# A change to a kernel

A Trainium2 kernel in raw Bass. Each change is traced through the code before it is run; then its result is given, and at the end why.

## The inputs

From the reference program:

~~~python
D_MODEL = 1024
BATCH = 1
SEQ = 128
DEPTH = 2
DEC_BATCH = 1
DEC_SEQ = 512
PAST_LEN = 128
GRID_W = 64
POS_BASE = 10000.0
EPS = 1e-6
A_HEADS = 4
A_DK = 128
A_DV = 128
A_DIM = A_HEADS * A_DV
SHORT_CONV = 7
CHUNK = 64
B_CH = D_MODEL // 2
B_CONV = 31
MIX_WIDTH = A_DIM + B_CH
P_AB = 4 * A_DIM + 4 * A_HEADS + 2 * B_CH
C_GROUPS = 8
PEER_HEADS = 8
PEER_KEYS = 128
PEER_N = PEER_KEYS * PEER_KEYS
PEER_DK = 128
PEER_TOPK = 16
PEER_BLOCK = 128
kernel_name = 'hybrid_deltanet_conformer_fnet_peer_diffusion_step'
F32 = jnp.float32
_drawn_inputs = setup_inputs
def setup_inputs(seed: int = 0) -> dict:
    key = jax.random.key(seed)
    ks = jax.random.split(key, 32)
    ne = (DEPTH + 1) // 2
    no = DEPTH // 2
    nrm = lambda i, shape, scale: jax.random.normal(ks[i], shape, F32) * scale
    dt = jnp.exp(jax.random.uniform(ks[12], (ne, 2, A_HEADS), F32, math.log(1e-3), math.log(0.1)))
    return {
        'x_prompt': nrm(0, (BATCH, SEQ, D_MODEL), 1.0),
        'x_sample': nrm(1, (DEC_BATCH, DEC_SEQ, D_MODEL), 1.0),
        'state_delta': nrm(2, (DEC_BATCH, ne, 2, A_HEADS, A_DK, A_DV), 0.1),
        'c': nrm(3, (DEC_BATCH, D_MODEL), 1.0),
        'c_ctx': nrm(4, (D_MODEL,), 1.0),
        'ada_w': nrm(5, (DEPTH, D_MODEL, 6 * D_MODEL), 0.5 * D_MODEL ** -0.5),
        'ada_b': nrm(6, (DEPTH, 6 * D_MODEL), 0.02),
        'norm1_g': 1.0 + nrm(7, (DEPTH, D_MODEL), 0.02),
        'norm2_g': 1.0 + nrm(8, (DEPTH, D_MODEL), 0.02),
        'w_in_ab': nrm(9, (ne, D_MODEL, P_AB), D_MODEL ** -0.5),
        'conv_qkv_w': nrm(10, (ne, SHORT_CONV, 3 * A_DIM), SHORT_CONV ** -0.5),
        'a_log': jnp.log(jax.random.uniform(ks[11], (ne, 2, A_HEADS), F32, 1.0, 16.0)),
        'dt_bias': dt + jnp.log(-jnp.expm1(-dt)),
        'delta_norm_g': 1.0 + nrm(13, (ne, A_DV), 0.02),
        'conf_dw_w': nrm(14, (ne, B_CONV, B_CH), B_CONV ** -0.5),
        'conf_dw_b': nrm(15, (ne, B_CH), 0.02),
        'conf_ln_g': 1.0 + nrm(16, (ne, B_CH), 0.02),
        'conf_ln_b': nrm(17, (ne, B_CH), 0.02),
        'w_out_ab': nrm(18, (ne, MIX_WIDTH, D_MODEL), MIX_WIDTH ** -0.5),
        'w_out_c': nrm(19, (no, D_MODEL, D_MODEL), D_MODEL ** -0.5),
        'peer_wq': nrm(20, (DEPTH, D_MODEL, PEER_HEADS * 2 * PEER_DK), D_MODEL ** -0.5),
        'peer_k1': nrm(21, (DEPTH, PEER_HEADS, PEER_KEYS, PEER_DK), PEER_DK ** -0.5),
        'peer_k2': nrm(22, (DEPTH, PEER_HEADS, PEER_KEYS, PEER_DK), PEER_DK ** -0.5),
        'peer_u': nrm(23, (DEPTH, PEER_N, D_MODEL), D_MODEL ** -0.5),
        'peer_v': nrm(24, (DEPTH, PEER_N, D_MODEL), 0.5),
        'final_norm_g': 1.0 + nrm(25, (D_MODEL,), 0.02),
    }
def setup_inputs(seed=0):
    import zlib
    import numpy as np
    out = dict(_drawn_inputs(seed))
    spreads = {}
    factors = {'state_delta': 5.589,
     'norm2_g': 19.276,
     'delta_norm_g': 75.809,
     'conf_dw_b': 5.543,
     'conf_ln_g': 74.504,
     'conf_ln_b': 75.687,
     'final_norm_g': 23.697}
    for name, (base, spread) in spreads.items():
        noise = np.random.default_rng([zlib.crc32(name.encode()), seed]).standard_normal(out[name].shape)
        drawn = base * np.exp(spread * noise) if base else spread * noise
        out[name] = jnp.asarray(drawn.astype(out[name].dtype))
    for name, factor in factors.items():
        out[name] = (out[name] * factor).astype(out[name].dtype)
    return out
~~~

## The kernel

This version passes the check below. Parts that the changes do not touch are left out, as marked.

~~~python
from contextlib import ExitStack
import numpy as np
import concourse.bass as bass
from concourse import mybir
F32 = mybir.dt.float32
F32R = mybir.dt.float32r
U32 = mybir.dt.uint32
ALU = mybir.AluOpType
ACT = mybir.ActivationFunctionType
AX = mybir.AxisListType
P = 128
D = 1024
NC = D // P
S_CTX, S_DEC = 128, 512
T = S_CTX + S_DEC
TILES = T // P
SEGS = ((0, S_CTX), (S_CTX, T))
HALF = T // 2
# ... lines 19 to 21 left out
HEADS = 4
DK = 128
TAPS_A = 7
TAPS_B = 31
PAD_A = TAPS_A // 2
PAD_B = TAPS_B // 2
LEN_A = T + 3 * PAD_A
LEN_B = T + 3 * PAD_B
B_CH = D // 2
# ... lines 31 to 37 left out
class Sems:
    def __init__(self, nc, stage):
        self.nc, self.stage, self.taken = nc, stage, []
# ... lines 41 to 43 left out
    def close(self):
        self.nc.clear_and_free_semaphores(self.taken)
        self.nc.all_engine_barrier()
class Steps:
    def __init__(self, eng, sem):
        self.eng, self.sem, self.n = eng, sem, 0
    def done(self, ins):
        ins.then_inc(self.sem, 1)
# ... lines 52 to 58 left out
class LoopSteps(Steps):
    def __init__(self, eng, sem, t, per):
        super().__init__(eng, sem)
        self.t, self.per = t, per
    def wait(self, n=None):
        self.eng.wait_ge(self.sem, self.t * self.per + (self.n if n is None else n))
    def close(self):
        assert self.n == self.per, self.n
def hold(eng, sem, value):
    eng.wait_ge(sem, value)
    eng.nop(nofuse=True)
def load_stage(nc, m, d):
    sm = Sems(nc, "load")
    loaded, added = sm("loaded"), sm("added")
    with nc.sbuf_tensor("pos", [P, NC, S_DEC], F32) as pos:
        with nc.Block() as block:
            @block.sync
            def _(sp):
                for dst, src in ((m["xT"], d["xT"]), (m["mats"], d["mats"]), (m["gains"], d["gains"]),
                                 (pos, d["pos"])):
                    sp.dma_start(dst[:], src).then_inc(loaded, 16)
            @block.vector
            def _(dve):
                dve.wait_ge(loaded, 64)
                for c in range(NC):
                    x = m["xT"][:, c, S_CTX:T]
                    nc.vector.tensor_tensor(x, x, pos[:, c, :], ALU.add).then_inc(added, 1)
                nc.vector.memset(m["ones"][:], 1.0).then_inc(added, 1)
                dve.wait_ge(added, NC + 1)
    sm.close()
SLAB = 512
SLABS = 6 * D // SLAB
WINDOW = 2 * (2 * SLABS - 1)
class Modulation:
    def __init__(self, nc, sm, es, m, d, l, first, count):
        self.nc, self.m, self.d, self.l, self.first, self.count = nc, m, d, l, first, count
        self.full, self.used = ([sm(f"slab_{x}{j}") for j in range(2)] for x in ("full", "used"))
        self.rows_ready, self.turned, self.steps = sm("rows_ready"), sm("mod_turned"), sm("mod_steps")
        self.slab = es.enter_context(nc.sbuf_tensor(f"slab{l}{first}", [P, 2, NC, SLAB], F32))
        self.rows = es.enter_context(nc.sbuf_tensor(f"modrows{l}{first}", [P, SLAB], F32))
        self.sums = es.enter_context(nc.psum_tensor(f"modsums{l}{first}", [P, SLAB], F32))
        self.mod_ps = es.enter_context(nc.psum_tensor(f"modps{l}{first}", [P, SLAB // P, 2 * count], F32))
    def load(self, sp):
        for n in range(self.count):
# ... lines 103 to 110 stand in the diff
                mm = self.nc.tensor.matmul(self.sums[0:2 * self.count, :], self.m["window"][:, c, w0:w0 + 2 * self.count],
                                           self.slab[:, n % 2, c, :], start=n == 0 and c == 0, stop=n == self.count - 1 and c == NC - 1)
            mm.then_inc(self.used[n % 2], 1)
    def take_rows(self, act):
        for s in self.used:
            act.wait_ge(s, self.count // 2)
        self.nc.scalar.copy(self.rows[0:2 * self.count, :], self.sums[0:2 * self.count, :]).then_inc(self.rows_ready, 1)
    def turn(self, pe):
        k = 2 * self.count
        pe.wait_ge(self.rows_ready, 1)
        for b in range(SLAB // P):
            mm = self.nc.tensor.transpose(self.mod_ps[:, b, :], self.rows[0:k, b * P:(b + 1) * P], self.m["mats"][0:k, IDENT, 0:k])
        mm.then_inc(self.turned, 1)
    def finish(self, dve):
        m, l, b = self.m, self.l, SLAB // P
        st = Steps(dve, self.steps)
        dve.wait_ge(self.turned, 1)
        cols = slice(b * self.first, b * (self.first + self.count))
        st.link(self.nc.vector.tensor_tensor(
            m["mod"][:, l].rearrange("p a c k -> p (a c) k")[:, cols].rearrange("p (n b) k -> p b n k", b=b),
            self.mod_ps[:].rearrange("p b (n k) -> p b n k", k=2),
            m["adab"][:, l, cols].rearrange("p (n b) -> p b n", b=b).unsqueeze(3).to_broadcast([P, b, self.count, 2]), ALU.add))
        parts = range(self.first * SLAB // D, (self.first + self.count) * SLAB // D)
        for n in range(2):
            if 1 + 3 * n in parts:
                st.link(self.nc.vector.scalar_tensor_tensor(
                    out=m["amul"][:, l, n], in0=m["mod"][:, l, 1 + 3 * n], scalar=1.0,
                    in1=m["gains"][:, 2 * l + n, :].unsqueeze(2).to_broadcast([P, NC, 2]), op0=ALU.add, op1=ALU.mult))
def ada_stage(nc, m, d):
    sm = Sems(nc, "ada")
    cond_full, cleared, cond_ready = sm("cond_full"), sm("cleared"), sm("cond_ready")
    with ExitStack() as es:
        cond = es.enter_context(nc.sbuf_tensor("cond", [P, NC, 2], F32))
        mod = Modulation(nc, sm, es, m, d, 0, 0, 2 * D // SLAB)
# ... lines 145 to 151 left out
        def _(act):
            act.wait_ge(cond_full, 32)
            act.wait_ge(cleared, 1)
            nc.scalar.activation(m["window"][:, :, WINDOW // 2 - 1:WINDOW // 2 + 1], cond[:], ACT.Silu).then_inc(cond_ready, 1)
# ... lines 156 to 166 left out
def sum_of_squares(nc, pe, ones, sq, sq_ready, sq_used, psums, n):
    for c in range(n):
        pe.wait_ge(sq_ready, c + 1)
        for (a, b), ps in zip(SEGS, psums):
            mm = nc.tensor.matmul(ps[:, 0:b - a], ones[:], sq[:, c % 2, a:b], start=c == 0, stop=c == n - 1)
        mm.then_inc(sq_used, 1)
def norm_stage(nc, m, tag, mul, add, out):
    sm = Sems(nc, tag)
    sq_ready, sq_used, var_ready, std_ready, steps = (sm(x) for x in ("sq_ready", "sq_used", "var_ready", "std_ready", "steps"))
# ... lines 176 to 178 left out
    with nc.sbuf_tensor(tag + "sq", [P, 2, T], F32) as sq, nc.sbuf_tensor(tag + "var", [P, T], F32) as var, \
            nc.sbuf_tensor(tag + "rstd", [P, T], F32) as rstd, nc.sbuf_tensor(tag + "xn", [P, 2, T], F32) as xn, \
            nc.sbuf_tensor(tag + "h", [P, 2, T], F32) as h, \
            nc.psum_tensor(tag + "ssA", [P, 128], F32) as ssA, nc.psum_tensor(tag + "ssB", [P, 512], F32) as ssB:
        with nc.Block() as block:
            @block.scalar
            def _(act):
                for c in range(NC):
                    if c >= 2:
                        act.wait_ge(sq_used, c - 1)
                    nc.scalar.activation(sq[:, c % 2, :], xT[:, c, :], ACT.Square).then_inc(sq_ready, 1)
                act.wait_ge(var_ready, 2)
                nc.scalar.activation(rstd[:], var[:], ACT.Sqrt).then_inc(std_ready, 1)
# ... lines 192 to 199 left out
            def _(dve):
                st = Steps(dve, steps)
                dve.wait_ge(sq_used, NC)
                for (a, b), ps in zip(SEGS, (ssA, ssB)):
                    nc.vector.tensor_scalar(var[:, a:b], ps[:, 0:b - a], 1.0 / D, EPS, ALU.mult, ALU.add).then_inc(var_ready, 1)
                dve.wait_ge(std_ready, 1)
                st.link(nc.vector.reciprocal(var[:], rstd[:]))
                for c in range(NC):
# ... lines 208 to 210 left out
                    for k, (a, b) in enumerate(SEGS):
                        nc.vector.tensor_scalar(h[:, c % 2, a:b], xn[:, c % 2, a:b], mul(c, k), add(c, k),
                                                ALU.mult, ALU.add if add(c, k) is not None else ALU.bypass).then_inc(h_ready, 1)
# ... lines 214 to 232 left out
def run_ahead(eng, n_it, prepare, take):
    prepare(0, 0)
    with eng.Fori(0, n_it - 1) as i:
# ... lines 236 to 238 left out
        take(i, 1)
    prepare(n_it - 1, 1)
    take(n_it - 1, 0)
    take(n_it - 1, 1)
def block_products(nc, ps, j, whi, wlo, hi, lo, beside=()):
    beside, gap = list(beside), 2 * NC * 3 // max(len(beside), 1)
    for k in range(2):
        for c in range(NC):
            for n, (x, y) in enumerate(((whi, hi), (whi, lo), (wlo, hi))):
                if beside and ((k * NC + c) * 3 + n) % gap == gap - 1:
                    beside.pop(0)()
                mm = nc.tensor.matmul(ps[:, k, 0:HALF], x[:, j, c * P:(c + 1) * P], y[:, c, k * HALF:(k + 1) * HALF],
                                      start=c == 0 and n == 0, stop=c == NC - 1 and n == 2)
# ... lines 252 to 263 stand in the diff
        psums = (ps0, ps1)
        def take(eng, i, j):
            eng.wait_ge(mm_done[j], i + 2)
            if store is not None:
                eng.wait_ge(stored[j], (i + 1) * 16)
            eng.nop(nofuse=True)
            evacuate(i * 2 + j, j, psums[j]).then_inc(evac_done[j], 1)
            if store is not None:
                hold(eng, evac_done[j], i + 2)
                buf, dram = store
                eng.dma_start(dram[bass.ds(i * 2 + j, 1)].rearrange("o p n -> p (o n)"), buf[:, j]).then_inc(stored[j], 16)
        with nc.Block() as block:
            @block.sync
            def _(sp):
# ... lines 278 to 283 stand in the diff
                        sp.dma_start(raw[:, j], w_dram[bass.ds(i * 2 + j, 1)].rearrange("o p n -> p (o n)")).then_inc(raw_full[j], 16)
            @block.scalar
            def _(act):
                def split_hi(i, j):
                    act.wait_ge(raw_full[j], (i + 1) * 16)
                    act.wait_ge(mm_done[j], i + 1)
                    nc.scalar.copy(whi[:, j, :], raw[:, j, :]).then_inc(hi_done[j], 1)
                if on_act:
                    run_ahead(act, n_it, split_hi, lambda i, j: take(act, i, j))
                    for x in stored or ():
                        act.wait_ge(x, 16 * (n_it + 1))
                else:
                    with act.Fori(0, n_it) as i:
                        for j in range(2):
                            split_hi(i, j)
            @block.vector
            def _(dve):
                def split_lo(i, j):
# ... lines 302 to 310 stand in the diff
            def _(pe):
                with pe.Fori(0, n_it) as i:
                    for j in range(2):
                        pe.wait_ge(split[j], i + 2)
                        pe.wait_ge(evac_done[j], i + 1)
                        block_products(nc, psums[j], j, whi, wlo, hi, lo).then_inc(mm_done[j], 1)
    sm.close()
def copy_out(nc, dst, first=0):
    def evacuate(n, j, ps):
        return nc.scalar.copy(halves(dst[:, bass.ds(n + first, 1), :].rearrange("p o t -> p (o t)")), ps[:, :, 0:HALF])
    return evacuate
def add_to_x(nc, m, gate):
    def evacuate(n, j, ps):
        for half, a, b, k in PIECES:
            x = m["xT"][:, bass.ds(n, 1), a:b].rearrange("p o t -> p (o t)")
            g = gate[:, bass.ds(n, 1), k:k + 1].rearrange("p o t -> p (o t)")
# ... lines 327 to 336 left out
def experts_in_stage(nc, m, tag, d, l, hi, lo, q_dram, a_dram, g_dram):
    sm = Sems(nc, tag)
# ... lines 339 to 342 left out
        sm(x) for x in ("keys_full", "q_full", "scored", "s_taken", "steps", "exp_ready", "exp_done", "ready", "turned",
                        "t_taken", "g_stored"))
    USES = TILE_BLOCKS // 2
    REST = P - TILES * TILE_BLOCKS
    with ExitStack() as es:
        sb = lambda n, shape, dt=F32: es.enter_context(nc.sbuf_tensor(tag + n, shape, dt))
        raw = sb("raw", [P, 2, D])
# ... lines 350 to 373 left out
        def _(sp):
# ... lines 375 to 377 left out
            def load(t, b):
                j = b % 2
                hold(sp, split[j], t * USES + (b // 2 + 1))
                sp.dma_start(raw[:, j], d["u"][l][bass.ds(t * TILE_BLOCKS + b, 1)].rearrange("o p n -> p (o n)")).then_inc(raw_full[j], 16)
            with sp.Fori(0, TILES) as t:
                load(t, 0)
                hold(sp, scored, t + 1)
                sp.dma_start(qt[:], q_dram[:, :, bass.ds(t * P, P)].rearrange("h p t -> p h t")).then_inc(q_full, 16)
# ... lines 386 to 390 left out
        def _(pe):
# ... lines 392 to 399 left out
            def products(t, b):
                j = b % 2
                pe.wait_ge(split[j], t * USES + (b // 2 + 2))
                pe.wait_ge(evac_done[j], t * USES + (b // 2 + 1))
                block_products(nc, psums[j], j, whi, wlo, hi, lo, [lambda q=q: quad(t, q) for q in quads(b)]).then_inc(mm_done[j], 1)
# ... lines 405 to 424 left out
        def _(act):
            def split_hi(t, b):
# ... lines 427 to 429 left out
                nc.scalar.copy(whi[:, j, :], raw[:, j, :]).then_inc(hi_done[j], 1)
            def take(t, b):
# ... lines 432 to 434 left out
                nc.scalar.activation(halves(a_out[:, j, :]), psums[j][:, :, 0:HALF], ACT.Gelu_apprx_tanh).then_inc(evac_done[j], 1)
                hold(act, evac_done[j], t * USES + (n + 2))
                act.dma_start(a_dram[bass.ds(t * TILE_BLOCKS + b, 1)].rearrange("o p n -> p (o n)"), a_out[:, j]).then_inc(stored[j], 16)
            act.dma_start(keys[:], d["keys"][l]).then_inc(keys_full, 16)
            split_hi(0, 0)
            with act.Fori(0, TILES) as t:
                for b in range(TILE_BLOCKS):
# ... lines 442 to 463 left out
                    if b >= TILE_BLOCKS - STORES:
                        i0 = (b - TILE_BLOCKS + STORES) * (P // STORES)
                        i1 = i0 + P // STORES
                        act.dma_start(g_dram[i0:i1, :, bass.ds(t * P, P)].rearrange("i p t -> p i t"), g[:, i0:i1]).then_inc(g_stored, 16)
# ... lines 468 to 475 left out
        def _(dve):
            v = nc.vector
            def split_lo(t, b):
                j = b % 2
                dve.wait_ge(hi_done[j], t * USES + (b // 2 + 1))
                v.tensor_tensor(wlo[:, j, :], raw[:, j, :], whi[:, j, :].bitcast(F32), ALU.subtract).then_inc(split[j], 1)
# ... lines 482 to 491 left out
            with dve.Fori(0, TILES) as t:
# ... lines 493 to 510 left out
                for b in range(TILE_BLOCKS):
# ... lines 512 to 531 left out
                    if b == 9:
                        st.wait()
                        v.tensor_tensor(ex[:], sv[:], sv[:, :, 0:1].to_broadcast([P, PEER_HEADS, TOPK]), ALU.subtract).then_inc(exp_ready, 1)
                        flat = si[:].rearrange("p h k -> p (h k)")
# ... lines 536 to 540 left out
                    if b == 11:
# ... lines 542 to 544 left out
                        v.tensor_tensor(gate[:], ex[:], rden[:].unsqueeze(2).to_broadcast([P, PEER_HEADS, TOPK]), ALU.mult).then_inc(ready, 1)
# ... lines 546 to 551 left out
def experts_out_stage(nc, m, tag, v_dram, g_dram, a_dram, gate):
    sm = Sems(nc, tag)
# ... lines 554 to 559 left out
    with ExitStack() as es:
        sb = lambda n, shape, dt=F32: es.enter_context(nc.sbuf_tensor(tag + n, shape, dt))
        raw = sb("raw", [P, 2, D])
# ... lines 563 to 571 left out
        def _(sp):
            credit(sp, v_split + w_ready + w_split + evac_done + chunk_done[0] + chunk_done[1])
            with sp.Fori(0, N_IT) as i:
                for s in range(2 * GRP):
                    r, u = s % 2, i * GRP + s // 2
                    hold(sp, v_split[r], u + 1)
                    sp.dma_start(raw[:, r], v_dram[bass.ds(i * 2 * GRP + s, 1)].rearrange("o p n -> p (o n)")).then_inc(v_full[r], 16)
                    hold(sp, w_ready[r], u + 1)
                    for k, src in enumerate((g_dram, a_dram)):
                        sp.dma_start(ga[:, r, k], src[bass.ds(i * 2 * GRP + s, 1)].rearrange("o p n -> p (o n)")).then_inc(g_full[r], 16)
        @block.scalar
        def _(act):
            with act.Fori(0, N_IT) as i:
                for s in range(2 * GRP):
# ... lines 586 to 588 left out
                    nc.scalar.copy(vhi[:, s, :], raw[:, r, :]).then_inc(v_hi[r], 1)
# ... lines 590 to 592 left out
        def _(pool):
            with pool.Fori(0, N_IT) as i:
                for s in range(2 * GRP):
                    r, u = s % 2, i * GRP + s // 2
                    hold(pool, v_hi[r], u + 1)
                    nc.gpsimd.tensor_tensor(vlo[:, s, :], raw[:, r, :], vhi[:, s, :].bitcast(F32), ALU.subtract).then_inc(v_split[r], 1)
        @block.vector
        def _(dve):
            def prepare(i, s):
# ... lines 602 to 604 left out
                nc.vector.tensor_tensor(w[:, r, :], ga[:, r, 0, :], ga[:, r, 1, :], ALU.mult).then_inc(w_ready[r], 1)
                dve.wait_ge(w_hi[r], u + 1)
                nc.vector.tensor_tensor(wlo[:, s, :], w[:, r, :], whi[:, s, :].bitcast(F32), ALU.subtract).then_inc(w_split[r], 1)
            def evacuate(i, grp, c):
# ... lines 609 to 667 left out
def decay_stage(nc, m, d, hi, lo, lg, beta, gcol):
    sm = Sems(nc, "decay")
    full, wsplit, made, steps, act_steps, summed = (sm(x) for x in ("full", "wsplit", "made", "steps", "act_steps", "summed"))
    with nc.sbuf_tensor("wab", [P, NC, 16], F32) as wab, nc.sbuf_tensor("wabhi", [P, NC, 16], F32R) as wabhi, \
            nc.sbuf_tensor("wablo", [P, NC, 16], F32R) as wablo, nc.sbuf_tensor("alog", [P, 2, 8], F32) as alog, \
            nc.sbuf_tensor("alpha", [P, TILES, 8], F32) as alpha, nc.sbuf_tensor("abuf", [P, 3, TILES, 8], F32) as abuf, \
            nc.psum_tensor("abps", [P, TILES, 16], F32) as abps, nc.psum_tensor("gps", [P, TILES, 8], F32) as gps:
        with nc.Block() as block:
            @block.sync
            def _(sp):
                sp.dma_start(wab[:], d["w_ab"]).then_inc(full, 16)
                sp.dma_start(alog[:], d["alog"]).then_inc(full, 16)
# ... lines 680 to 695 left out
            def _(act):
                st = Steps(act, act_steps)
                act.wait_ge(full, 32)
# ... lines 699 to 706 left out
            @block.vector
            def _(dve):
                st = Steps(dve, steps)
                dve.wait_ge(wsplit, 1)
                nc.vector.tensor_tensor(wablo[:], wab[:], wabhi[:].bitcast(F32), ALU.subtract).then_inc(wsplit, 1)
                dve.wait_ge(made, 1)
                st.link(nc.vector.tensor_tensor(alpha[:], abps[:, :, 0:8], alog[:, 1:2, :].to_broadcast([P, TILES, 8]), ALU.add))
                dve.wait_ge(act_steps, 1)
                st.link(nc.vector.tensor_scalar(alpha[:], alpha[:], 0.0, None, ALU.max))
                dve.wait_ge(act_steps, 5)
                st.link(nc.vector.tensor_tensor(alpha[:], alpha[:], abuf[:, 1], ALU.add))
                st.link(nc.vector.tensor_tensor(alpha[:], alpha[:], abuf[:, 2, 0:1, :].to_broadcast([P, TILES, 8]), ALU.mult))
                st.link(nc.vector.tensor_scalar(lg[:], alpha[:], -1.0, None, ALU.mult))
# ... lines 720 to 732 stand in the diff
            ExitStack() as es:
        psums = ((cA, cB), (cC, cD))
        mod = Modulation(nc, sm, es, m, d, 0, 2 * D // SLAB, 4 * D // SLAB)
# ... lines 736 to 760 stand in the diff
                    f = float(DK) if b < HEADS else 1.0
                    if b >= 2:
                        dve.wait_ge(std_ready, b - 1)
                    for (a0, a1), ps in zip(SEGS, psums[j]):
                        nc.vector.tensor_scalar(var[:, j, a0:a1], ps[:, 0:a1 - a0], f, f * EPS, ALU.mult, ALU.add).then_inc(var_ready, 1)
                    dve.wait_ge(std_ready, b + 1)
                    nc.vector.reciprocal(var[:, j, :], std[:, j, :]).then_inc(inv_ready, 1)
                    dve.wait_ge(inv_ready, b + 1)
                    for a0, a1 in SEGS:
                        x = dst[:, b, col_a(a0):col_a(a0) + a1 - a0]
                        nc.vector.tensor_tensor(x, x, var[:, j, a0:a1], ALU.mult).then_inc(normed, 1)
                dve.wait_ge(normed, 4 * HEADS)
                mod.finish(dve)
            def root(act, b):
                act.wait_ge(var_ready, 2 * (b + 1))
                if b >= 2:
                    act.wait_ge(inv_ready, b - 1)
# ... lines 778 to 787 stand in the diff
                        act.wait_ge(sq_used, b - 1)
                    nc.scalar.activation(sq[:, b % 2, :], dst[:, b, :], ACT.Square).then_inc(sq_ready, 1)
# ... lines 790 to 801 stand in the diff
                    for (a0, a1), ps in zip(SEGS, psums[b % 2]):
# ... lines 803 to 808 stand in the diff
    NB = B_CH // P
    N = LEN_B - TAPS_B + 1
    full, sig, conv, sq_ready, sq_used, steps, act_steps, sum_done, centred, var_done, scaled, split = (
        sm(x) for x in ("full", "sig", "conv", "sq_ready", "sq_used", "steps", "act_steps", "sum_done", "centred",
                        "var_done", "scaled", "split"))
# ... lines 814 to 823 stand in the diff
            def _(sp):
                sp.dma_start(w[:], d["conf_w"]).then_inc(full, 16)
                mod.load(sp)
            @block.scalar
            def _(act):
                st = Steps(act, act_steps)
                for b in range(NB):
                    nc.scalar.activation(conf[:, NB + b, :], conf[:, NB + b, :], ACT.Sigmoid).then_inc(sig, 1)
                mod.take_rows(act)
                act.wait_ge(centred, NB)
                for b in range(NB):
                    if b >= 2:
                        act.wait_ge(sq_used, b - 1)
                    nc.scalar.activation(sq[:, b % 2, :], acc[:, b, :], ACT.Square).then_inc(sq_ready, 1)
                act.wait_ge(var_done, 2)
                st.link(nc.scalar.activation(mean[:], rstd[:], ACT.Sqrt))
                act.wait_ge(scaled, NB)
# ... lines 841 to 844 left out
                for b in range(NB):
                    nc.scalar.copy(hi[:, first + b, :], out[:, b, :]).then_inc(split, 1)
                act.wait_ge(split, NB)
            @block.tensor
            def _(pe):
                mod.products(pe)
                mod.turn(pe)
                for c0, a, e in cols:
                    ps = bA if a == 0 else bB
                    pe.wait_ge(conv, NB * (TAPS_B + 2) + 4)
# ... lines 855 to 857 left out
                for b in range(NB):
                    pe.wait_ge(sq_ready, b + 1)
# ... lines 860 to 862 left out
                    mm.then_inc(sq_used, 1)
            @block.vector
            def _(dve):
                st = Steps(dve, steps)
                v = nc.vector
                zeros = ((0, PAD_B), (PAD_B + S_CTX, 2 * PAD_B + S_CTX), (LEN_B - PAD_B, LEN_B))
                for a, e in zeros:
                    v.memset(hh[:, :, a:e], 0.0).then_inc(conv, 1)
                v.memset(rstd[:], 1.0).then_inc(conv, 1)
                dve.wait_ge(sig, NB)
                for b in range(NB):
                    for k, (a, e) in enumerate(SEGS):
                        c0 = a + PAD_B * (k + 1)
                        v.tensor_tensor(hh[:, b, c0:c0 + e - a], conf[:, b, a:e], conf[:, NB + b, a:e], ALU.mult).then_inc(conv, 1)
                dve.wait_ge(full, 16)
                base = 4 + 2 * NB
                dve.wait_ge(conv, base)
                for tap in range(TAPS_B):
                    for b in range(NB):
                        x, wt = hh[:, b, tap:tap + N], w[:, b, tap:tap + 1]
                        if tap == 0:
                            ins = v.tensor_scalar(acc[:, b, :], x, wt, w[:, b, TAPS_B:TAPS_B + 1], ALU.mult, ALU.add)
                        else:
                            dve.wait_ge(conv, base + (tap - 1) * NB + b + 1)
                            ins = v.scalar_tensor_tensor(out=acc[:, b, :], in0=x, scalar=wt, in1=acc[:, b, :], op0=ALU.mult, op1=ALU.add)
                        ins.then_inc(conv, 1)
                dve.wait_ge(conv, base + TAPS_B * NB)
# ... lines 890 to 896 left out
                dve.wait_ge(centred, NB)
                dve.wait_ge(sq_used, NB)
                for c0, a, e in cols:
                    v.tensor_scalar(rstd[:, c0:c0 + e - a], (bA if a == 0 else bB)[:, 0:e - a], 1.0 / B_CH, EPS,
                                    ALU.mult, ALU.add).then_inc(var_done, 1)
# ... lines 902 to 906 left out
                for b in range(NB):
                    v.tensor_scalar(acc[:, b, :], acc[:, b, :], w[:, b, TAPS_B + 1:TAPS_B + 2], w[:, b, TAPS_B + 2:TAPS_B + 3],
                                    ALU.mult, ALU.add).then_inc(scaled, 1)
# ... lines 910 to 916 left out
    sm = Sems(nc, "tok")
# ... lines 918 to 938 left out
def delta_stage(nc, m, d, qkv, tok, lg, beta, gcol, o_acc, state_out):
    sm = Sems(nc, "delta")
# ... lines 941 to 946 left out
    with ExitStack() as es:
        sb = lambda n, shape, dt=F32: es.enter_context(nc.sbuf_tensor("dl_" + n, shape, dt))
# ... lines 949 to 968 left out
        def _(sp):
            sp.dma_start(masks[:], d["masks"]).then_inc(masked_in, 16)
            sp.dma_start(states[1][:], d["state"]).then_inc(full, 16)
# ... lines 972 to 975 left out
        def _(pe):
            for n, (tiles, k) in enumerate(units):
# ... lines 978 to 1017 left out
                if n == 1:
                    pe.wait_ge(full, 16)
# ... lines 1020 to 1068 left out
        def _(dve):
# ... lines 1070 to 1074 left out
            for n, (tiles, k) in enumerate(units):
# ... lines 1076 to 1110 left out
                v.tensor_tensor(nm[:], dt_[:], bbc[:], ALU.mult).then_inc(nmat, 1)
                for level in range(LEVELS):
                    a = n * LEVELS + level
                    for dr in range(2):
# ... lines 1115 to 1117 left out
                        v.tensor_tensor(Qt[:, hs, :], gbc[:, hs, :], mask, ALU.mult).then_inc(qt_done, 1)
# ... lines 1119 to 1125 left out
                for dr in range(2):
# ... lines 1127 to 1130 left out
                    v.tensor_tensor(o, o, bbc[:, heads(dr), :], ALU.add).then_inc(o_add, 1)
                if n == 1:
                    dve.wait_ge(full, 16)
                for dh in range(DH):
                    dve.wait_ge(s_mm, 2 * n + dh // HEADS + 1)
                    v.scalar_tensor_tensor(out=S[:, dh, :], in0=S[:, dh, :], scalar=egl[:, dh:dh + 1], in1=kk[:, dh, :],
                                           op0=ALU.mult, op1=ALU.add).then_inc(s_new, 1)
# ... lines 1138 to 1140 left out
def gated_norm_stage(nc, m, o_acc, z, hi, lo):
    sm = Sems(nc, "onorm")
    sq_ready, made, var_ready, std_ready, steps, out_ready, hi_ready, root_used = (
        sm(x) for x in ("sq_ready", "made", "var_ready", "std_ready", "steps", "out_ready", "hi_ready", "root_used"))
    with nc.sbuf_tensor("osq", [P, HEADS, T], F32) as sq, nc.sbuf_tensor("ovar", [P, HEADS, T], F32) as var, \
            nc.psum_tensor("oA", [P, 512], F32) as oA, nc.psum_tensor("oB", [P, 512], F32) as oB:
        with nc.Block() as block:
            @block.scalar
            def _(act):
                for h in range(HEADS):
                    nc.scalar.activation(sq[:, h, :], o_acc[:, h, :], ACT.Square).then_inc(sq_ready, 1)
                act.wait_ge(var_ready, 2 * HEADS)
                nc.scalar.activation(sq[:], var[:], ACT.Sqrt).then_inc(std_ready, 1)
                for h in range(HEADS):
                    act.wait_ge(out_ready, h + 1)
                    nc.scalar.copy(hi[:, h, :], o_acc[:, h, :]).then_inc(hi_ready, 1)
            @block.tensor
            def _(pe):
                for h in range(HEADS):
                    pe.wait_ge(sq_ready, h + 1)
                    if h:
                        pe.wait_ge(var_ready, 2 * h)
# ... lines 1163 to 1166 left out
            def _(dve):
                st = Steps(dve, steps)
                v = nc.vector
                for h in range(HEADS):
                    dve.wait_ge(made, h + 1)
                    for (a, b), ps in zip(SEGS, (oA, oB)):
                        v.tensor_scalar(var[:, h, a:b], ps[:, 0:b - a], 1.0 / DK, EPS, ALU.mult, ALU.add).then_inc(var_ready, 1)
                dve.wait_ge(std_ready, 1)
# ... lines 1175 to 1177 left out
                for h in range(HEADS):
                    v.tensor_tensor(o_acc[:, h, :], o_acc[:, h, :], z[:, h, :], ALU.mult).then_inc(out_ready, 1)
# ... lines 1180 to 1184 left out
def fourier_stage(nc, m, d, hi, lo, out_hi, out_lo):
    sm = Sems(nc, "dft")
    full, dhi, dlo, one_mm, one_hi, one_lo, two_mm, two_hi, two_lo, two_out = (
        sm(x) for x in ("full", "dhi", "dlo", "one_mm", "one_hi", "one_lo", "two_mm", "two_hi", "two_lo", "two_out"))
    NCHAN, NCTX, NSEQ = 2 * P, 2 * P, 8 * S_DEC
    NALL = NCHAN + NCTX + NSEQ
    with ExitStack() as es:
        sb = lambda n, shape, dt=F32: es.enter_context(nc.sbuf_tensor("ft_" + n, shape, dt))
# ... lines 1193 to 1201 left out
        def _(sp):
            sp.dma_start(dft[:], d["dft"]).then_inc(full, 16)
        @block.scalar
        def _(act):
            act.wait_ge(full, 16)
            nc.scalar.copy(dfthi[:], dft[:]).then_inc(dhi, 1)
            for g in range(NC):
# ... lines 1209 to 1220 left out
                for (a, b), ps in zip(SEGS, (psA, psB)):
                    nc.scalar.copy(f2[:, a:b], ps[:, 0:b - a]).then_inc(two_out, 1)
# ... lines 1223 to 1265 left out
def build(nc, d, out, stop=None):
    with ExitStack() as top:
        sb = lambda es, n, shape, dt=F32: es.enter_context(nc.sbuf_tensor(n, shape, dt))
# ... lines 1269 to 1273 left out
            "mod": sb(top, "mod", [P, DEPTH, 6, NC, 2]),
            "amul": sb(top, "amul", [P, DEPTH, 2, NC, 2]),
        }
        hi, lo = sb(top, "hi", [P, NC, T], F32R), sb(top, "lo", [P, NC, T], F32R)
# ... lines 1278 to 1288 left out
        for l in range(DEPTH):
# ... lines 1290 to 1294 left out
            else:
                fourier_stage(nc, m, d, hi, lo, hi, lo)
                w_out = d["w_out_c"]
            project_stage(nc, f"wo{l}", w_out, NC, hi, lo, False, add_to_x(nc, m, m["mod"][:, l, 2]))
            if stop == f"mix{l}":
                return
            norm(f"n2{l}", l, 1)
            peer(nc, m, d, f"p{l}", l, hi, lo, q_dram, g_dram, a_dram)
            if stop == f"peer{l}":
                return
        norm_stage(nc, m, "fin", lambda c, k: m["gains"][:, 2 * DEPTH, c:c + 1], lambda c, k: None, out["yT"])
def even_mixer(nc, m, d, hi, lo, state_out):
    with ExitStack() as es:
        sb = lambda e, n, shape, dt=F32: e.enter_context(nc.sbuf_tensor(n, shape, dt))
        qkv = sb(es, "qkv", [P, 3 * HEADS, LEN_A - TAPS_A + 1])
# ... lines 1310 to 1332 stand in the diff
            o_acc = sb(inner, "o_acc", [P, HEADS, T])
            tokens_stage(nc, m, qkv, tok)
            delta_stage(nc, m, d, qkv, tok, lg, beta, gcol, o_acc, state_out)
            gated_norm_stage(nc, m, o_acc, z, hi, lo)
def peer(nc, m, d, tag, l, hi, lo, q_dram, g_dram, a_dram):
    with nc.sbuf_tensor(tag + "q", [P, 2, T], F32) as q:
        def query_out(n, j, ps):
            return nc.scalar.copy(halves(q[:, j, :]), ps[:, :, 0:HALF])
        project_stage(nc, tag + "q", d["wq"][l], NSC, hi, lo, True, query_out, store=(q, q_dram))
    experts_in_stage(nc, m, tag + "u", d, l, hi, lo, q_dram, a_dram, g_dram)
    experts_out_stage(nc, m, tag + "v", d["v"][l], g_dram, a_dram, m["mod"][:, l, 5])
def blocks(w):
    w = np.asarray(w)
    *lead, k, n = w.shape
    w = w.reshape(*lead, k // P, P, n // P, P)
    return np.ascontiguousarray(np.moveaxis(w, -2, -4).swapaxes(-3, -2)).reshape(*lead, n // P, P, k)
# ... lines 1349 to 1367 left out
def layout(x_prompt, x_sample, state_delta, c, c_ctx, ada_w, ada_b, norm1_g, norm2_g, w_in_ab, conv_qkv_w, a_log, dt_bias,
           delta_norm_g, conf_dw_w, conf_dw_b, conf_ln_g, conf_ln_b, w_out_ab, w_out_c, peer_wq, peer_k1, peer_k2,
           peer_u, peer_v, final_norm_g):
    A = HEADS * DK
    g = np.asarray
    col = lambda v: g(v).reshape(-1, P).T
    w_in = g(w_in_ab)[0]
    z0, ab0, cf0 = 3 * A, 4 * A, 4 * A + 4 * HEADS
    gains = np.stack([x for l in range(DEPTH) for x in (col(norm1_g[l]), col(norm2_g[l]))] + [col(final_norm_g)]
                     + [np.repeat(g(delta_norm_g)[0][:, None], NC, 1)], 1)
    keys = np.stack([g(peer_k1), g(peer_k2)], 2)
    u = g(peer_u).reshape(DEPTH, P, P, NC, P)
    v = g(peer_v).reshape(DEPTH, P, P, D)
    ac = np.ascontiguousarray
    return {
        "xT": chunked(np.concatenate([g(x_prompt)[0], g(x_sample)[0]], 0).T),
        "pos": position_embedding(),
        "mats": constants()[0],
        "masks": constants()[1],
        "dft": dft_matrices(),
        "gains": ac(gains),
        "cond": chunked(np.stack([g(c_ctx), g(c)[0]], 1)),
# ... lines 1390 to 1398 stand in the diff
        "state": ac(g(state_delta)[0, 0].reshape(2 * HEADS, DK, DK).transpose(1, 0, 2)),
        "w_out_ab": blocks(g(w_out_ab)[0]),
        "w_out_c": blocks(g(w_out_c)[0]),
        "wq": blocks(peer_wq),
        "keys": ac(keys.transpose(0, 4, 1, 2, 3)).reshape(DEPTH, P, NSC, P),
        "u": ac(u.transpose(0, 2, 4, 3, 1)).reshape(DEPTH, P, P, D),
        "v": ac(v.transpose(0, 2, 1, 3)),
    }
def kernel(**inputs):
    import concourse.bacc as bacc
    from concourse.bass_utils import run_bass_kernel_spmd
    arrays = {f"in_{k}": a for k, a in layout(**inputs).items()}
    nc = bacc.Bacc("TRN2", target_bir_lowering=False, num_devices=1)
    d = {k[3:]: nc.dram_tensor(k, a.shape, mybir.dt.from_np(a.dtype), kind="ExternalInput").ap() for k, a in arrays.items()}
    out = {"yT": nc.dram_tensor("out_yT", (P, NC, T), F32, kind="ExternalOutput").ap(),
# ... lines 1414 to 1419 left out
~~~

## The check

Each version is built for the chip and then run in the instruction-level simulator with its race detector on. The run must end, and the outputs must be finite and agree with the reference within bounds. A version can fail by a data race, a semaphore race, a deadlock, NaN or inf, wrong values, a read of memory that it has not written, or a refusal by the build. The simulator fills memory that was never written with NaN and refuses most reads of bytes that still belong to an earlier tile. The race detector takes semaphore waits and drains, with what follows from them, as order. Queue order serves between TensorE's matmuls and transposes, except in the row-tile case below; on another engine it does not order a compute instruction's write after an earlier compute instruction's read, whatever the distance. It also counts as data races, when nothing orders them, two engines on one PSUM bank and 32-partition quadrant, reads included; two matmuls from different row tiles of one tiling mode into one bank and quadrant; and two Pool instructions in which different Q7 cores both read or both write the same 16 partitions, the cores being counted from each operand's start partition. A wait on an engine's compute instruction covers its earlier compute instructions. Most reads of SBUF or PSUM bytes last written under another tensor's name are refused, padding included.

## Change 1, to the kernel above

~~~diff
--- before.py
+++ after.py
@@ -103,8 +103,8 @@
             if n >= 2:
                 sp.wait_ge(self.used[n % 2], n // 2)
             sp.dma_start(self.slab[:, n % 2], self.d["ada_w"][self.l * SLABS + self.first + n]).then_inc(self.full[n % 2], 16)
-    def products(self, pe):
-        for n in range(self.count):
+    def products(self, pe, slabs=None):
+        for n in slabs or range(self.count):
             pe.wait_ge(self.full[n % 2], 16 * (n // 2 + 1))
             w0 = 2 * (SLABS - 1 - n)
             for c in range(NC):
@@ -252,12 +252,13 @@
     return mm
 def halves(x):
     return x.rearrange("p (k t) -> p k t", k=2)
-def project_stage(nc, tag, w_dram, nb, hi, lo, on_act, evacuate, store=None):
+def project_stage(nc, tag, w_dram, nb, hi, lo, on_act, evacuate, store=None, beside=None):
     sm = Sems(nc, tag)
     raw_full, hi_done, split, mm_done, evac_done = (
         [sm(f"{x}{j}") for j in range(2)] for x in ("raw_full", "hi_done", "split", "mm_done", "evac_done"))
     stored = [sm(f"stored{j}") for j in range(2)] if store is not None else None
     n_it = nb // 2
+    other = beside(sm) if beside else None
     with nc.sbuf_tensor(tag + "raw", [P, 2, NC * P], F32) as raw, nc.sbuf_tensor(tag + "whi", [P, 2, NC * P], F32R) as whi, \
             nc.sbuf_tensor(tag + "wlo", [P, 2, NC * P], F32R) as wlo, \
             nc.psum_tensor(tag + "ps0", [P, 2, 512], F32) as ps0, nc.psum_tensor(tag + "ps1", [P, 2, 512], F32) as ps1:
@@ -278,6 +279,8 @@
                 credit(sp, split + mm_done + evac_done)
                 if store is not None:
                     credit(sp, stored, 16)
+                if other:
+                    other.load(sp)
                 with sp.Fori(0, n_it) as i:
                     for j in range(2):
                         hold(sp, split[j], i + 1)
@@ -302,9 +305,15 @@
                     dve.wait_ge(hi_done[j], i + 1)
                     nc.vector.tensor_tensor(wlo[:, j, :], raw[:, j, :], whi[:, j, :].bitcast(F32), ALU.subtract).then_inc(split[j], 1)
                 if on_act:
+                    if other:
+                        other.start(dve)
                     with dve.Fori(0, n_it) as i:
                         for j in range(2):
                             split_lo(i, j)
+                            if other:
+                                other.step(dve, i, j)
+                    if other:
+                        other.finish(dve, n_it)
                 else:
                     run_ahead(dve, n_it, split_lo, lambda i, j: take(dve, i, j))
             @block.tensor
@@ -720,13 +729,41 @@
                 dve.wait_ge(summed, 1)
                 st.link(nc.vector.tensor_copy(gcol[:], gps[:]))
     sm.close()
-def short_conv_stage(nc, m, d, src, dst):
+class ShortConvolution:
+    def __init__(self, nc, sm, d, src, dst, w):
+        self.nc, self.d, self.src, self.dst, self.w = nc, d, src, dst, w
+        self.full, self.padded, self.conv = sm("conv_full"), sm("padded"), sm("conv")
+    def load(self, sp):
+        sp.dma_start(self.w[:], self.d["conv_w"]).then_inc(self.full, 16)
+    def start(self, dve):
+        for a, e in ((0, PAD_A), (PAD_A + S_CTX, 2 * PAD_A + S_CTX), (LEN_A - PAD_A, LEN_A)):
+            self.nc.vector.memset(self.src[:, :, a:e], 0.0).then_inc(self.padded, 1)
+        dve.wait_ge(self.padded, 3)
+        dve.wait_ge(self.full, 16)
+    def step(self, dve, i, j):
+        v, n = self.nc.vector, LEN_A - TAPS_A + 1
+        half = (TAPS_A + 1) // 2
+        for tap in range(j * half, min((j + 1) * half, TAPS_A)):
+            if tap:
+                hold(dve, self.conv, i * (2 * TAPS_A) + 2 * tap)
+            for e in range(2):
+                b = bass.ds(i * 2 + e, 1)
+                flat = lambda ap: ap.rearrange("p o t -> p (o t)")
+                x, wt, out = flat(self.src[:, b, tap:tap + n]), flat(self.w[:, b, tap:tap + 1]), flat(self.dst[:, b, :])
+                if tap == 0:
+                    ins = v.tensor_scalar(out, x, wt, None, ALU.mult)
+                else:
+                    ins = v.scalar_tensor_tensor(out=out, in0=x, scalar=wt, in1=out, op0=ALU.mult, op1=ALU.add)
+                ins.then_inc(self.conv, 1)
+    def finish(self, dve, n_it):
+        dve.wait_ge(self.conv, n_it * 2 * TAPS_A)
+def qkv_norm_stage(nc, m, d, dst, z_in, z):
     sm = Sems(nc, "conv")
     NB = 3 * HEADS
     N = LEN_A - TAPS_A + 1
-    padded, full, conv, sq_ready, sq_used, var_ready, std_ready, inv_ready, normed, silued = (
-        sm(x) for x in ("padded", "full", "conv", "sq_ready", "sq_used", "var_ready", "std_ready", "inv_ready", "normed", "silued"))
-    with nc.sbuf_tensor("convw", [P, NB, TAPS_A], F32) as w, nc.sbuf_tensor("csq", [P, 2, N], F32) as sq, \
+    sq_ready, sq_used, var_ready, std_ready, inv_ready, normed, silued = (
+        sm(x) for x in ("sq_ready", "sq_used", "var_ready", "std_ready", "inv_ready", "normed", "silued"))
+    with nc.sbuf_tensor("csq", [P, 2, N], F32) as sq, \
             nc.sbuf_tensor("cvar", [P, 2, T], F32) as var, nc.sbuf_tensor("cstd", [P, 2, T], F32) as std, \
             nc.psum_tensor("cA", [P, 512], F32) as cA, nc.psum_tensor("cB", [P, 512], F32) as cB, \
             nc.psum_tensor("cC", [P, 512], F32) as cC, nc.psum_tensor("cD", [P, 512], F32) as cD, \
@@ -736,25 +773,9 @@
         with nc.Block() as block:
             @block.sync
             def _(sp):
-                sp.dma_start(w[:], d["conv_w"]).then_inc(full, 16)
                 mod.load(sp)
             @block.vector
             def _(dve):
-                zeros = ((0, PAD_A), (PAD_A + S_CTX, 2 * PAD_A + S_CTX), (LEN_A - PAD_A, LEN_A))
-                for a, e in zeros:
-                    nc.vector.memset(src[:, :, a:e], 0.0).then_inc(padded, 1)
-                dve.wait_ge(padded, 3)
-                dve.wait_ge(full, 16)
-                for tap in range(TAPS_A):
-                    for b in range(NB):
-                        x, wt = src[:, b, tap:tap + N], w[:, b, tap:tap + 1]
-                        if tap == 0:
-                            ins = nc.vector.tensor_scalar(dst[:, b, :], x, wt, None, ALU.mult)
-                        else:
-                            dve.wait_ge(conv, (tap - 1) * NB + b + 1)
-                            ins = nc.vector.scalar_tensor_tensor(out=dst[:, b, :], in0=x, scalar=wt, in1=dst[:, b, :],
-                                                                 op0=ALU.mult, op1=ALU.add)
-                        ins.then_inc(conv, 1)
                 for b in range(2 * HEADS):
                     j = b % 2
                     dve.wait_ge(sq_used, b + 1)
@@ -778,10 +799,9 @@
                 nc.scalar.activation(std[:, b % 2, :], var[:, b % 2, :], ACT.Sqrt).then_inc(std_ready, 1)
             @block.scalar
             def _(act):
-                mod.take_rows(act)
                 for b in range(NB):
-                    act.wait_ge(conv, NB * (TAPS_A - 1) + b + 1)
                     nc.scalar.activation(dst[:, b, :], dst[:, b, :], ACT.Silu).then_inc(silued, 1)
+                nc.scalar.activation(z[:], z_in, ACT.Silu).then_inc(silued, 1)
                 for b in range(2 * HEADS):
                     act.wait_ge(silued, b + 1)
                     if b >= 2:
@@ -790,12 +810,12 @@
                     if b >= 1:
                         root(act, b - 1)
                 root(act, 2 * HEADS - 1)
-                act.wait_ge(silued, NB)
+                mod.take_rows(act)
+                act.wait_ge(silued, NB + 1)
             @block.tensor
             def _(pe):
-                mod.products(pe)
-                mod.turn(pe)
                 for b in range(2 * HEADS):
+                    mod.products(pe, range(b, b + 1))
                     pe.wait_ge(sq_ready, b + 1)
                     if b >= 2:
                         pe.wait_ge(var_ready, 2 * (b - 1))
@@ -803,6 +823,7 @@
                         mm = nc.tensor.matmul(ps[:, 0:a1 - a0], m["ones"][:], sq[:, b % 2, col_a(a0):col_a(a0) + a1 - a0],
                                               start=True, stop=True)
                     mm.then_inc(sq_used, 1)
+                mod.turn(pe)
     sm.close()
 def conformer_stage(nc, m, d, conf, hi, lo, first):
     sm = Sems(nc, "conf")
@@ -814,10 +835,10 @@
     with nc.sbuf_tensor("hh", [P, NB, LEN_B], F32) as hh, nc.sbuf_tensor("acc", [P, NB, N], F32) as acc, \
             nc.sbuf_tensor("bw", [P, NB, TAPS_B + 3], F32) as w, nc.sbuf_tensor("bsq", [P, 2, N], F32) as sq, \
             nc.sbuf_tensor("bmean", [P, N], F32) as mean, nc.sbuf_tensor("brstd", [P, N], F32) as rstd, \
-            nc.sbuf_tensor("bout", [P, NB, T], F32) as out, \
             nc.psum_tensor("bA", [P, 512], F32) as bA, nc.psum_tensor("bB", [P, 512], F32) as bB, \
             ExitStack() as es:
         cols = ((0, 0, S_CTX), (S_CTX + PAD_B, S_CTX, T))
+        out = conf[:, 0:NB, :]
         mod = Modulation(nc, sm, es, m, d, 1, 0, SLABS)
         with nc.Block() as block:
             @block.sync
@@ -1310,23 +1331,23 @@
         z = sb(es, "z", [P, HEADS, T])
         lg, beta, gcol = (sb(es, n, [P, TILES, 2 * HEADS]) for n in ("lg", "beta", "gcol"))
         with ExitStack() as inner:
-            conf = sb(inner, "conf", [P, 2 * B_CH // P, T])
+            zc = sb(inner, "zc", [P, HEADS + 2 * B_CH // P, T])
+            conf = zc[:, HEADS:, :]
             before = inner.enter_context(ExitStack())
             raw = sb(before, "qkvraw", [P, 3 * HEADS, LEN_A])
+            taps = sb(before, "convw", [P, 3 * HEADS, TAPS_A])
             def padded(n, j, ps):
                 for half, a, b, k in PIECES:
                     c0 = a + PAD_A * (k + 1)
                     last = nc.scalar.copy(raw[:, bass.ds(n, 1), c0:c0 + b - a].rearrange("p o t -> p (o t)"),
                                           ps[:, half, a - half * HALF:b - half * HALF])
                 return last
-            def silu_out(n, j, ps):
-                return nc.scalar.activation(halves(z[:, bass.ds(n, 1), :].rearrange("p o t -> p (o t)")), ps[:, :, 0:HALF], ACT.Silu)
             project_stage(nc, "wqkv", d["w_qkv"], 3 * HEADS, hi, lo, True, padded)
-            project_stage(nc, "wz", d["w_z"], HEADS, hi, lo, True, silu_out)
-            project_stage(nc, "wcf", d["w_conf"], 2 * B_CH // P, hi, lo, True, copy_out(nc, conf))
+            project_stage(nc, "wzc", d["w_zc"], HEADS + 2 * B_CH // P, hi, lo, True, copy_out(nc, zc),
+                          beside=lambda sm: ShortConvolution(nc, sm, d, raw, qkv, taps))
+            before.close()
             decay_stage(nc, m, d, hi, lo, lg, beta, gcol)
-            short_conv_stage(nc, m, d, raw, qkv)
-            before.close()
+            qkv_norm_stage(nc, m, d, qkv, zc[:, 0:HEADS, :], z)
             conformer_stage(nc, m, d, conf, hi, lo, HEADS)
         with ExitStack() as inner:
             tok = sb(inner, "tok", [P, 2, TILES, HEADS, P])
@@ -1390,9 +1411,8 @@
         "adab": ac(g(ada_b).reshape(DEPTH, 48, P).transpose(2, 0, 1)),
         "ada_w": ac(g(ada_w).reshape(DEPTH, NC, P, 12, 512).transpose(0, 3, 2, 1, 4)).reshape(DEPTH * 12, P, NC, 512),
         "w_qkv": blocks(w_in[:, 0:z0]),
-        "w_z": blocks(w_in[:, z0:ab0]),
+        "w_zc": blocks(np.concatenate([w_in[:, z0:ab0], w_in[:, cf0:]], 1)),
         "w_ab": chunked(w_in[:, ab0:cf0]),
-        "w_conf": blocks(w_in[:, cf0:]),
         "alog": ac(np.broadcast_to(np.stack([g(a_log)[0].reshape(-1), g(dt_bias)[0].reshape(-1)]), (P, 2, 2 * HEADS))),
         "conv_w": chunked(g(conv_qkv_w)[0].T),
         "conf_w": chunked(np.concatenate([g(conf_dw_w)[0].T, g(conf_dw_b)[0][:, None], g(conf_ln_g)[0][:, None], g(conf_ln_b)[0][:, None]], 1)),
~~~

### Trace

1. Hunks in order.
- `products` takes `slabs`.
- `project_stage` takes `beside`, builds `other = beside(sm)`, calls `other.load(sp)`, then `start`, `step` and `finish` on the vector queue.
- `short_conv_stage` becomes `ShortConvolution` (semaphores conv_full, padded, conv) plus `qkv_norm_stage`, which loses the convolution, gains a Silu from `z_in` to `z`, moves `take_rows` and `turn` to the end and interleaves slabs.
- `conformer_stage` drops "bout" and sets `out = conf[:, 0:NB, :]`.
- `even_mixer` holds `zc` (12 blocks) and `convw`, merges two projections and closes `before` earlier.
- `layout` replaces w_z and w_conf by w_zc.

2. Slabs. `slabs or range(self.count)` with `range(0, 1)`: a one-element range is truthy, so b=0 is handled. The count is 4*1024/512 = 8 and the loop has 2*HEADS = 8 trips, so n runs 0..7. `conformer_stage` passes nothing and keeps 12.
At n=0 `full[0]` must reach 16; at n=5 `full[1]` must reach 48; at n=7 it must reach 64. The loader at n=6 waits `used[0] >= 3`, supplied by slabs 0, 2 and 4. These counts agree.

3. Does a start matmul between slabs destroy the running sum? `sums` gets start only at n=0, c=0. The interleaved matmuls use `start=True` into cA to cD. Each of these is [P, 512] F32, 2 KiB, one whole bank, as is `sums`. The PSUM page says the clear covers only the bank written, so the bits of `sums` survive eight rounds. `turn` writes `mod_ps`, outside those full banks, and only after all of them.

4. Waits in `qkv_norm_stage` for a cycle. PE trip b: products(b), then `sq_ready >= b+1`. ACT issues 12 Silus, the z Silu, then Square(b) after `silued >= b+1` and, for b>=2, `sq_used >= b-1`. After Square(b) comes root(b-1), needing `var_ready >= 2b`, made by DVE after `sq_used >= b`.
At b=0 nothing is needed but data. At b=4 ACT needs `sq_used >= 3`, var_ready 8 and inv_ready 2, all from earlier trips, var_ready 8 ahead of DVE trip 3's own wait on `std_ready`. After root(7), `take_rows` needs 4 on each `used`, reached by slabs 6 and 7. PE's `turn` waits `rows_ready`, then DVE's `finish` waits `turned`. `normed` gets 2*8 = 16 = 4*HEADS. No instruction waits on a later one of its own chain.

5. Removed waits. `act.wait_ge(conv, ...)` went with the convolution. Who orders Silu after the taps? `finish` holds `dve.wait_ge(self.conv, n_it * 2 * TAPS_A)` = 84, and `sm.close()` follows with `all_engine_barrier()`. Dst is complete when the next stage begins.
Does DVE's in-place multiply of dst race ACT's Silu or Square? It follows `std_ready >= b+1`, signalled by root(b), which ACT issues after Square(b); a wait covers earlier instructions. The z Silu reads `zc` written in the projection and its completion is `silued >= NB + 1` = 13.

6. The convolution loop. n_it = 12/2 = 6; blocks i*2+e cover 0..11. half = 4, so j=0 takes taps 0..3 and j=1 takes 4..6.
i=0, j=0: tap 0 issues two increments; tap 1 waits 2; tap 3 waits 6; total 8. j=1: tap 4 waits 8, tap 6 waits 12; total 14. i=3: tap 0 has no wait but touches fresh blocks 6 and 7; tap 1 waits 42+2 = 44, which is exactly the count after its two tap-0 writes. i=5: tap 6 waits 82; final 84.
Each wait equals all increments issued so far, so the read-modify-write of `out` is ordered for both blocks. One engine alone increments `conv`, in queue order, so no other increment can satisfy it.

7. Is the padding written and ordered? LEN_A = 649; memsets cover 0..3, 131..134, 646..649. The evacuation of wqkv put context at 3..131 and decoder at 134..646. Tap 6 reads 6..649. `dve.wait_ge(self.padded, 3)` precedes reads, and `raw` itself was filled in the previous stage behind its barrier. Taps arrive by DMA, and `self.full >= 16` is the full increment the DMA page demands.

8. Interaction with the projection. `split_lo(i, j)` waits `hi_done[j] >= i+1`, signalled by ACT; ACT does not wait on `conv`. A slow step delays `split`, but DVE's own waits in a step are on its own issued instructions. The loop ends. The step touches raw, convw and qkv; the projection touches its own buffers, hi, lo and `zc`. Nothing overlaps; on_act is True here, so DVE touches no PSUM.

9. Operands. `flat(self.w[:, b, tap:tap + 1])` is [P, 1] fp32 at a run-time offset, the same form as `g` built in `add_to_x` from `gate[:, bass.ds(n, 1), k:k + 1]`. x, out are [P, 643]; qkv's rows are 649-7+1 = 643. All start at partition 0, so the two-input quadrant warning of the Vector page does not bite. How many registers the builder needs for these offsets is not printed.

10. Space. zc adds 10240 B over conf and convw 336 B during the projections, where 24576 B of weights are live. The old convolution held raw with slab 32768, rows 2048 and about 15 KiB of scratch, which was larger. In the conformer, zc's extra 10240 is offset by dropping bout's 4*640*4 = 10240. `before.close()` frees the last opened tensors, raw and convw, keeping `zc`.

11. In-place `out`. conf blocks 0..3 are read by DVE into `hh`; blocks 4..7 carry the sigmoids. The writer of `out` is in left-out lines, around `act.wait_ge(scaled, NB)`. If ACT writes there, `scaled` comes after DVE waited `conv >= base`, which covers the hh products. If DVE writes later, that same wait stands before it. `out[:, b, :]` keeps the shape [P, T] and the reads follow under the name zc. Slicing `conf` as a view works as on a tensor.

12. Layout. w_zc has 512+1024 columns, 12 blocks, z first; `conf = zc[:, HEADS:, :]` is 8 blocks; `zc[:, 0:HEADS, :]` is z. Silu applied after a plain fp32 copy gives the same value. Were w_z and w_conf used elsewhere? Printed lines show only the replaced calls.

13. Weighing: no fault was found. The riskiest new access is the chained tap update inside the vector loop, closed by `hold(dve, self.conv, i * (2 * TAPS_A) + 2 * tap)`; next is `out` over conf, closed by `dve.wait_ge(conv, base)`. Remaining doubt is the builder's handling of run-time offsets and the unseen writer of `out`. The forecast is a pass.

Verdict before the run: it passes the check (chance of passing: 83 in 100).

### Result

The version passed the check.

## Why change 1 passed

A near version was refused by the build:

~~~text
AssertionError: ran out of SBUF while allocating tensor slab10 (dt.float32[128, 2, 8, 512]); need 32768B, have 30688B (base=198656, top=229344)
  line 1313, in build: even_mixer(nc, m, d, hi, lo, out["state"])
  line 1351, in even_mixer: conformer_stage(nc, m, d, conf, hi, lo, HEADS)
  line 842, in conformer_stage: mod = Modulation(nc, sm, es, m, d, 1, 0, SLABS)
  line 97, in __init__: self.slab = es.enter_context(nc.sbuf_tensor(f"slab{l}{first}", [P, 2, NC, SLAB], F32))
~~~

From that version to this one:

~~~diff
--- before.py
+++ after.py
@@ -836,8 +836,8 @@
             nc.sbuf_tensor("bw", [P, NB, TAPS_B + 3], F32) as w, nc.sbuf_tensor("bsq", [P, 2, N], F32) as sq, \
             nc.sbuf_tensor("bmean", [P, N], F32) as mean, nc.sbuf_tensor("brstd", [P, N], F32) as rstd, \
-            nc.sbuf_tensor("bout", [P, NB, T], F32) as out, \
             nc.psum_tensor("bA", [P, 512], F32) as bA, nc.psum_tensor("bB", [P, 512], F32) as bB, \
             ExitStack() as es:
         cols = ((0, 0, S_CTX), (S_CTX + PAD_B, S_CTX, T))
+        out = conf[:, 0:NB, :]
         mod = Modulation(nc, sm, es, m, d, 1, 0, SLABS)
         with nc.Block() as block:
~~~

The deciding place is SBUF in `conformer_stage`. The merged buffer `zc` holds 12 blocks of 640 fp32, 30720 B per partition, where `conf` held 8, 20480 B. It stays allocated through that stage, beside the separate `z`. That is 10240 B more.

The near version kept `bout`, [P, NB, T] fp32 = 4*640*4 = 10240 B, and the build stopped at `slab10`: 32768 B needed, 30688 B left, 2080 B short. The only lines that differ are the removal of `bout` and `out = conf[:, 0:NB, :]`. Without `bout`, 40928 B remain at that point; the slab and its 2048 B of rows take 34816 B, leaving 6112 B. The deciding rule, that every live tensor must fit below the allocator's top, comes from the message.

The reuse also has to be safe. In the printed lines the old contents of blocks 0 to 3 of `conf` are read only to form `hh`, and `dve.wait_ge(conv, base)`, with base = 12, covers those products before any tap. The lines that write `out` are left out; the pass shows the checker found no conflict there.

The convolution now inside the projection is kept in order by `hold(dve, self.conv, i * (2 * TAPS_A) + 2 * tap)`, which equals all increments issued so far.

The trace in hindsight. The forecast was right. Step 10 decided it: zc's extra 10240 B "is offset by dropping bout", the exact edit separating this version from the refused one. It balanced old against new without forming the slack, and the message confirms the balance was needed.



Step 11 rested on left-out lines, reasoning over both possible writers of `out`; step 12 on printed calls only. The result settles, for the build and simulator, the doubts about run-time offsets and the unseen writer of `out`. Neither has been run on a chip here.

To carry over. When buffers are merged and one part then outlives its old use, add the extra bytes to each later stage where the merged buffer is still live, and check both that every live tensor there still fits below the allocator's top, freeing something if not, and that any reused region's last read is covered by a wait or an explicit drain before it is overwritten.
